# A change to a kernel

A Trainium2 kernel in raw Bass. Each change is traced through the code before it is run; then its result is given, and at the end why.

## The inputs

From the reference program:

~~~python
D_MODEL = 1024
BATCH = 1
SEQ = 256
DEPTH = 2
CHUNK = 64
Q_BLOCK = 128
ROPE_THETA = 10000.0
EPS = 1e-6
HG_HEADS = 4
HG_DIM = 128
HG_WIDTH = HG_HEADS * HG_DIM
AT_HEADS = 8
AT_KV_HEADS = 2
AT_DIM = 64
AT_WIDTH = AT_HEADS * AT_DIM
KV_WIDTH = AT_KV_HEADS * AT_DIM
IDX_HEADS = 4
IDX_DIM = 64
TOPK_MAX = 256
EVEN_IN = 4 * HG_WIDTH + AT_WIDTH + 2 * KV_WIDTH + IDX_HEADS * IDX_DIM + IDX_DIM + IDX_HEADS
MIX_WIDTH = HG_WIDTH + AT_WIDTH
SSM_INNER = 2 * D_MODEL
SSM_HEAD_DIM = 64
SSM_HEADS = SSM_INNER // SSM_HEAD_DIM
SSM_GROUPS = 4
SSM_STATE = 128
SSM_CONV = 4
SSM_CONV_CH = SSM_INNER + 2 * SSM_GROUPS * SSM_STATE
ODD_IN = SSM_INNER + SSM_CONV_CH + SSM_HEADS
MOE_GROUPS = 4
MOE_PER_GROUP = 8
MOE_EXPERTS = MOE_GROUPS * MOE_PER_GROUP
MOE_TOPK = 2
MOE_FF = 512
N_EVEN = (DEPTH + 1) // 2
N_ODD = DEPTH // 2
kernel_name = "hybrid_hgrn2_dsa_mamba2_hmoe"
~~~

## The kernel

This version passes the check below. Parts that the changes do not touch are left out, as marked.

~~~python
import numpy as np
D, S, P = 1024, 256, 128
KT = D // P
NT = S // P
RING = 6
UNIT = 4096
EPS = 1e-6
NEG = -1.0e30
GONE = -3.0e38
MARK = 3.0e38
HG = 4
TOPK = 64
EXPERTS, GROUP, CAP, FF = 32, 4, 32, 512
NGROUPS = EXPERTS // GROUP
ROUNDS = S // CAP
MIX_UNITS = (9, 15)
STEP_UNITS = 3 * GROUP
SSM_H, SSM_G = 32, 4
NL, AHEAD = 5, 3
ORDER = [(0, 0), (0, 1), (1, 0), (1, 1), (1 - 1, 2), (2, 0), (2, 1), (1, 2), (3, 0), (3, 1), (2, 2), (3, 2)]
C_ID, C_M3, C_STRICT, C_ADM, C_CS, C_IOTA, C_THR = 0, 128, 512, 640, 1152, 1280, 1312
C_END = 1320
V_MIX, V_FFN, V_HG, V_LB, V_OD, V_CB, V_CW = 0, 16, 32, 36, 44, 60, 84
E_Q, E_F, E_I, E_G, E_AQ, E_AK, E_AV, E_IQ, E_IK = 0, 512, 1024, 1536, 2048, 2560, 2688, 2816, 3072
BATCHES = [(0, list(range(8))), (1, [0, 1, 4, 5]), (1, [2, 3, 6, 7])]
PE_ORDER = [("level", 0), ("unit", 5), ("score", 0), ("level", 1), ("level", 2), ("unit", 6), ("turn", 0), ("value", 0),
            ("score", 1), ("level", 3), ("level", 4), ("level", 5), ("turn", 1), ("value", 1),
            ("score", 2), ("level", 6), ("level", 7), ("level", 8), ("turn", 2), ("sum", 0), ("value", 2)]
DVE_ORDER = [("level", 0), ("keys", 0), ("mix", 1), ("mix", 2), ("score", 0), ("level", 1), ("mix", 3), ("level", 2), ("mix", 4),
             ("keys", 1), ("value", 0), ("score", 1), ("level", 3), ("mix", 5), ("level", 4), ("mix", 6), ("level", 5), ("mix", 7),
             ("value", 1), ("score", 2), ("level", 6), ("mix", 8), ("level", 7), ("level", 8), ("sum", 0), ("value", 2)]
ACT_ORDER = [("level", 1), ("unit", 5), ("level", 2), ("score", 0), ("level", 3), ("level", 4), ("unit", 6), ("turn", 0),
             ("score", 1), ("level", 5), ("level", 6), ("level", 7), ("turn", 1), ("score", 2), ("level", 8), ("turn", 2)]
# ... lines 34 to 39 stand in the diff
    return (unit + 3 * layer) % RING
def build(nc, A, out):
    import concourse.bass as bass
    from concourse import mybir
    from contextlib import ExitStack
    f32, i32 = mybir.dt.float32, mybir.dt.int32
    ALU, ACT, AX = mybir.AluOpType, mybir.ActivationFunctionType, mybir.AxisListType
    ctx = ExitStack()
    with ctx:
        def sb(name, shape, dt=f32, c=ctx):
            return c.enter_context(nc.sbuf_tensor(name, shape, dt))
        def sem(name):
            return ctx.enter_context(nc.semaphore(name))
        class Chain:
            def __init__(self, eng, s, base=0):
# ... lines 55 to 71 left out
        hT = sb("hT", [P, KT, S])
        vrow = sb("vrow", [96, 256])
        vT = sb("vT", [P, 184])
        wr = sb("wr", [P, 2, KT, 36])
# ... lines 76 to 78 left out
        ident = con[:, C_ID:C_ID + P]
        mask3 = con[:, C_M3:C_M3 + 384]
# ... lines 81 to 85 left out
        bank = [ctx.enter_context(nc.psum_tensor(f"bank{i}", [P, 512], f32)) for i in range(8)]
# ... lines 87 to 90 left out
        with ExitStack() as c:
# ... lines 92 to 94 left out
            tt_ = sb("tt_", [P, 8, S], c=c)
            av = sb("av", [P, NT, P], c=c)
            iw = sb("iw", [P, NT, 4], c=c)
            sc = sb("sc", [P, NT, S], c=c)
            wk = sb("wk", [P, NT, S], c=c)
# ... lines 100 to 102 left out
            qT = sb("qT", [P, HG, S], c=c)
            kk = sb("kk", [P, HG, S], c=c)
            lb_ = sb("lb_", [P, HG, S], c=c)
            bb = sb("bb", [P, HG, S], c=c)
# ... lines 107 to 109 left out
            aX = sb("aX", [P, HG, P], c=c)
            lbv = sb("lbv", [P, 40], c=c)
            qkn = sb("qkn", [P, 2, 64], c=c)
        xe = rb[:, :, :, :].rearrange("p a h d -> p (a h d)").rearrange("p (n h t) -> p n h t", n=2, h=HG)
        ee = ro[:, :, :, :].rearrange("p a h d -> p (a h d)").rearrange("p (n h t) -> p n h t", n=2, h=HG)
        pT = rt[:, 0:2, :].rearrange("p a n -> p (a n)")
        rl = rt[:, :, 0:256]
        with ExitStack() as c:
            zz = sb("zz", [P, NT, 2048], c=c)
            xs = sb("xs", [P, NT, 2048], c=c)
            xd = sb("xd", [P, NT, 2048], c=c)
            bT = sb("bT", [P, SSM_G, S], c=c)
            cT = sb("cT", [P, SSM_G, S], c=c)
            cv = sb("cv", [P, 3, 260], c=c)
            ca = sb("ca", [P, 3, S], c=c)
# ... lines 125 to 136 stand in the diff
            pg = sb("pg", [P, NT, GROUP, 4, CAP], c=c)
            xT = sb("xT", [P, KT, P], c=c)
            pgT = sb("pgT", [P, GROUP, NT, P], c=c)
            sg = sb("sg", [P, 2, P], c=c)
            he = sb("he", [P, 2, P], c=c)
            heT = sb("heT", [P, 2, P], c=c)
            ys = sb("ys", [P, 2, D], c=c)
            rtab = sb("rtab", [P, ROUNDS * NGROUPS, 8], c=c)
            gtab = sb("gtab", [P, ROUNDS * NGROUPS, 8], c=c)
            lg = sb("lg", [P, NT, 36], c=c)
            gp = sb("gp", [P, NT, 16], c=c)
            gr = sb("gr", [P, NT, 16], c=c)
            ep = sb("ep", [P, NT, 40], c=c)
            er = sb("er", [P, NT, 40], c=c)
            m8 = sb("m8", [P, 4, NT, 8], c=c)
# ... lines 152 to 155 left out
        in_con, in_lvl, in_vec = sem("in_con"), sem("in_lvl"), sem("in_vec")
        in_x = [sem(f"in_x{t}") for t in range(NT)]
        in_small, in_rb, in_even, in_odd, vec_ps, vec_ok = sem("in_small"), sem("in_rb"), sem("in_even"), sem("in_odd"), sem("vec_ps"), sem("vec_ok")
        full = [[sem(f"full{l}_{s}") for s in range(RING)] for l in range(2)]
        mixed = [sem(f"mixed{l}") for l in range(2)]
        used = [sem(f"used{l}") for l in range(2)]
        var_ok, root_ok, xn_ok, hT_ps, hT_v, hT_a = (sem(n) for n in ("var_ok", "root_ok", "xn_ok", "hT_ps", "hT_v", "hT_a"))
        sq_ok = sem("sq_ok")
        x_new = sem("x_new")
        dch, ach, pch = sem("dch"), sem("ach"), sem("pch")
        e_out = sem("e_out")
        rot_ok, rot_ps, rot_t = sem("rot_ok"), sem("rot_ps"), sem("rot_t")
        ix_ps, ix_rel, ix_ok, lb_in, lb_ex = sem("ix_ps"), sem("ix_rel"), sem("ix_ok"), sem("lb_in"), sem("lb_ex")
        qk_var, qk_root = sem("qk_var"), sem("qk_root")
        ql_ps, at_max, at_exp, at_tps, at_t, pv_ps, at_o = (sem(n) for n in
            ("ql_ps", "at_max", "at_exp", "at_tps", "at_t", "pv_ps", "at_o"))
        lb_ok, f_lin, f_log, k_ok, b_ok = sem("lb_ok"), sem("f_lin"), sem("f_log"), sem("k_ok"), sem("b_ok")
        ex_in, ex_out, lv_x, lv_ps, lv_ok = sem("ex_in"), sem("ex_out"), sem("lv_x"), sem("lv_ps"), sem("lv_ok")
        ov_ok, ho_ps, ho_var, ho_root, on_ok = sem("ov_ok"), sem("ho_ps"), sem("ho_var"), sem("ho_root"), sem("on_ok")
        mo_ps = [sem(f"mo_ps{l}") for l in range(2)]
        mo_acc = [sem(f"mo_acc{l}") for l in range(2)]
# ... lines 177 to 183 stand in the diff
        names = ("rt_ps", "rt_in", "rt_ex", "rt_sel", "rk_ps", "rt_ok", "s_ok", "pg_ok", "ga_ps", "xt_ok",
                 "pt_ps", "pt_ok", "si_ok", "he_ok", "ht_ps", "ht_ok", "yv_ok", "ya_ok", "scat", "acc", "mdc")
        M = [{n: sem(f"{n}{l}") for n in names} for l in range(2)]
        stored = sem("stored")
        w1v = A["moe_w1"].rearrange("l e (k p) f -> l e p k f", p=P)
        w3v = A["moe_w3"].rearrange("l e (k p) f -> l e p k f", p=P)
        w2v = A["moe_w2"].rearrange("l e (k p) n -> l e p k n", p=P)
        evin = A["ev_w_in"][0].rearrange("(k p) n -> p k n", p=P)
        evout = A["ev_w_out"][0].rearrange("(k p) n -> p k n", p=P)
        odin = A["od_w_in"][0].rearrange("(k p) n -> p k n", p=P)
        odout = A["od_w_out"][0].rearrange("(k p) n -> p k n", p=P)
        EVEN = [(E_AK, 512), (E_IK, 68), (E_AQ, 512), (E_F, 512), (E_Q, 512), (E_I, 512), (E_G, 512)]
        ODD = [(5120, 32), (4096, 512), (4608, 512)] + [(2048 + 512 * u, 512) for u in range(4)] + \
              [(512 * u, 512) for u in range(4)]
        def wslot(layer, unit, n):
            return ring[:, slot_of(layer, unit), 0:(UNIT // 512 if n <= 512 else 4) * n].rearrange("p (k n) -> p k n", n=n)
# ... lines 200 to 203 left out
        def _(sp):
            def load(layer, unit, halves):
                for dst, src in halves:
                    sp.dma_start(dst, src).then_inc(full[layer][slot_of(layer, unit)], 16)
            def in_unit(layer, unit, w, c0, n):
                d = wslot(layer, unit, n)
                load(layer, unit, [(d[:, 4 * h:4 * h + 4, :], w[:, 4 * h:4 * h + 4, c0:c0 + n]) for h in range(2)])
            def out_unit(layer, unit, w, k0):
                d = wslot(layer, unit, 1024)
# ... lines 213 to 236 left out
            for layer in range(2):
                for v in range(MIX_UNITS[layer]):
                    if v >= RING:
                        sp.wait_ge(mixed[layer], v - RING + 1)
                    elif layer == 1:
# ... lines 242 to 253 left out
                for j in range(STEP_UNITS):
                    if j == RING - 1:
                        sp.wait_ge(mo_acc[layer], NT)
                    elif j < RING:
                        sp.wait_ge(mixed[layer], MIX_UNITS[layer] + j - RING + 1)
# ... lines 259 to 272 left out
        def _(pe):
            mm, tr = nc.tensor.matmul, nc.tensor.transpose
            def loaded(layer, unit, extra=0):
                pe.wait_ge(full[layer][slot_of(layer, unit)], full_at(layer, unit) + extra)
            def norm_transposes(n):
                pe.wait_ge(x_new, 4 * n) if n else None
                for t in range(NT):
                    pe.wait_ge(xn_ok, 2 * n + t + 1)
                    for k in range(KT):
                        c0 = 256 * (k % 2) + P * t
                        last = tr(bank[k // 2][:, c0:c0 + P], xn[:, t, P * k:P * k + P], ident)
# ... lines 284 to 288 left out
            def rows_product(layer, unit, n, banks):
                w = wslot(layer, unit, n)
                for t in range(NT):
                    for k in range(KT):
                        last = mm(bank[banks[t]][:, 0:n], hT[:, k, P * t:P * t + P], w[:, k, :], start=(k == 0), stop=(k == KT - 1))
                last.then_inc(mixed[layer], 1)
            def cols_product(layer, unit, banks):
                w = wslot(layer, unit, 512)
                for c in range(4):
                    for k in range(KT):
                        last = mm(bank[banks[c // 2]][:, 256 * (c % 2):256 * (c % 2) + 256], w[:, k, P * c:P * c + P],
                                  hT[:, k, :], start=(k == 0), stop=(k == KT - 1))
                last.then_inc(mixed[layer], 1)
# ... lines 302 to 309 left out
            tr(bank[7][:, 0:84], vrow[0:84, 0:P], ident[0:84, 0:84])
            tr(bank[7][:, 84:180], vrow[0:96, P:2 * P], ident[0:96, 0:96]).then_inc(vec_ps, 1)
            norm_transposes(0)
            hT_ready(0)
            for u in range(4):
                loaded(0, u)
# ... lines 316 to 319 left out
                else:
                    rows_product(0, u, EVEN[u][1], ((0, 1), (2, 3))[u % 2])
            pe.wait_ge(rot_ok, 2)
            pe.wait_ge(vec_ok, 1)
            for s_ in range(8):
                for t in range(NT):
                    src = ro[:, t, 2 * s_:2 * s_ + 2, :].rearrange("p h d -> p (h d)")
                    last = tr(bank[4 + s_ // 2][:, 256 * (s_ % 2) + P * t:256 * (s_ % 2) + P * t + P], src, ident)
                if s_ % 2:
                    last.then_inc(rot_ps, 1)
            loaded(0, 4)
# ... lines 331 to 333 left out
            for t in range(NT):
                n = P * (t + 1)
                for h in range(4):
                    r0 = 64 * (h % 2)
                    last = mm(bank[4 + 2 * t + h % 2][:, n * (h // 2):n * (h // 2) + n], tt_[r0:r0 + 64, 5 + h // 2, P * t:P * t + P],
                              tt_[r0:r0 + 64, 7, 0:n], start=True, stop=True)
                last.then_inc(ix_ps, 1)
            def unit(u):
                loaded(0, u)
                pair_free("unit", u)
                rows_product(0, u, 512, PAIR["unit", u])
            def score(b):
# ... lines 346 to 350 left out
                for m, h in enumerate(heads):
                    r0, o = 64 * (h // 4), m % (len(heads) // 2)
                    last = mm(bank[4 + h // 4][:, n * o:n * o + n], tt_[r0:r0 + 64, h % 4, P * t:P * t + P],
                              tt_[r0:r0 + 64, 4, 0:n], start=True, stop=True)
                last.then_inc(ql_ps, 1)
            def turn(b):
                pe.wait_ge(at_exp, b + 1)
                for j in range(8):
                    last = tr(bank[6 + j // 4][:, P * (j % 4):P * (j % 4) + P], pr[:, P * j:P * j + P], ident)
                    if j % 4 == 3:
                        last.then_inc(at_tps, 1)
            def value(b):
                t, heads = BATCHES[b]
                pe.wait_ge(at_t, 2 * (b + 1))
                for m, h in enumerate(heads):
                    for s_ in range(t + 1):
                        j = m * (t + 1) + s_
                        last = mm(bank[4][:, 64 * m:64 * m + 64], pT[:, P * j:P * j + P], av[:, s_, 64 * (h // 4):64 * (h // 4) + 64],
                                  start=(s_ == 0), stop=(s_ == t))
                last.then_inc(pv_ps, 1)
            def level(v):
# ... lines 372 to 377 left out
                for t in range(NT if v < 8 else 1):
                    for h in range(HG):
                        o = bank[PAIR["level", v][t]][:, P * h:P * h + P]
                        if v == 0:
                            last = mm(o, kk[:, h, P * t:P * t + P], qT[:, h, P * t:P * t + P], start=True, stop=True)
                        else:
                            e, tq = xe[:, v % 2, h, :], t if v < 8 else 1
                            last = mm(o, e[:, P * t:P * t + P], e[:, P * tq:P * tq + P], start=True, stop=True)
                last.then_inc(lv_ps, 1)
            def hgrn_sum(_):
                pe.wait_ge(e_out, 7)
                pe.wait_ge(lv_ok, 9)
                for t in range(NT):
                    for h in range(HG):
                        for s_ in range(t + 1):
                            w = aX[:, h, :] if s_ < t else aT[:, t, h, :]
                            last = mm(bank[2 + t][:, P * h:P * h + P], w, vv[:, s_, P * h:P * h + P], start=(s_ == 0), stop=(s_ == t))
# ... lines 395 to 397 left out
            def out_projection(layer, src, dst, ready, banks_read):
                blocks = OUT_BLOCKS[layer]
                def transposes(u):
                    pe.wait_ge(*ready[u])
                    for b in (2 * u, 2 * u + 1):
                        if b >= 4:
                            pe.wait_ge(mo_t[layer], b - 3)
                        for i in range(2):
                            for t in range(NT):
                                k, c0 = 4 * blocks[u] + 2 * (b % 2) + i, 256 * i + P * t
                                last = tr(bank[4 + b % 4][:, c0:c0 + P], src[:, t, P * k:P * k + P], ident)
                        last.then_inc(mo_ps[layer], 1)
                def product(u):
                    unit = MIX_UNITS[layer] - len(blocks) + u
                    loaded(layer, unit)
                    pe.wait_ge(mo_t[layer], 2 * u + 2)
                    w = wslot(layer, unit, 1024)
                    end = u == len(blocks) - 1
                    for t in range(NT):
                        for k in range(4):
                            for h in range(2):
                                last = mm(bank[2 * t + h][:, :], dst[:, 4 * blocks[u] + k, P * t:P * t + P], w[:, k, 512 * h:512 * h + 512],
# ... lines 420 to 422 left out
                    if not end:
                        last.then_inc(mixed[layer], 1)
# ... lines 425 to 434 left out
            out_projection(0, xn, hT, [(at_o, 3), (on_ok, 1)], (ov_ok, 2))
            def moe(layer, n):
# ... lines 437 to 440 left out
                for t in range(NT):
                    for k in range(KT):
                        last = mm(bank[4][:, 36 * t:36 * t + 36], hT[:, k, P * t:P * t + P], wr[:, layer, k, :], start=(k == 0), stop=(k == KT - 1))
                last.then_inc(m["rt_ps"], 1)
                for a in range(4):
                    mm(bank[a][:, :], zero_b[:, 0:P], zero_b, start=True, stop=False)
                pe.wait_ge(m["rt_sel"], 1)
                for t in range(NT):
                    for s_ in range(t + 1):
                        mm(bank[5][:, 32 * t:32 * t + 32], strict if s_ == t else ones[:, 0:P], s32[:, 0, s_, :], start=(s_ == 0), stop=(s_ == t))
                for s_ in range(NT):
                    last = mm(bank[5][:, 64:96], ones[:, 0:P], s32[:, 0, s_, :], start=(s_ == 0), stop=(s_ == NT - 1))
# ... lines 453 to 456 left out
                with pe.Fori(0, nr * NGROUPS) as i:
                    pe.wait_ge(m["s_ok"], i + 1)
                    for k in range(KT):
                        for t in range(NT):
                            last = mm(bank[6 + k // 4][:, P * (k % 4):P * (k % 4) + P], xn[:, t, P * k:P * k + P],
# ... lines 462 to 464 left out
                    for e in range(GROUP):
                        for t in range(NT):
                            c0 = 256 * (e % 2) + P * t
                            last = tr(bank[4 + e // 2][:, c0:c0 + P], pg[:, t, e, :, :].rearrange("p j c -> p (j c)"), ident)
                    last.then_inc(m["pt_ps"], 1)
                    def up(e):
                        for part in range(2):
                            u = base + 3 * e + part
                            loaded(layer, u, i * 64)
                            w = ring[:, slot_of(layer, u), :].rearrange("p (k w f) -> p k w f", k=4, w=2)
                            for k in range(4):
                                for j in range(4):
                                    last = mm(bank[4 + e % 2][32 * j:32 * j + 32, 0:256], xT[:, 4 * part + k, CAP * e:CAP * e + CAP],
                                              w[:, k, :, P * j:P * j + P], start=(part == 0 and k == 0), stop=(part == 1 and k == 3))
                            last.then_inc(used[layer], 1)
                    def turn(e):
# ... lines 481 to 483 left out
                        tr(bank[6][:, 0:P], he[:, e % 2, :], ident).then_inc(m["ht_ps"], 1)
                    def down(e):
                        u = base + 3 * e + 2
                        loaded(layer, u, i * 64)
# ... lines 488 to 491 left out
                        for h in range(2):
                            for j in range(4):
                                last = mm(bank[6 + h][32 * j:32 * j + 32, :], heT[:, e % 2, CAP * j:CAP * j + CAP],
                                          w[:, j, 512 * h:512 * h + 512], start=True, stop=True)
                        last.then_inc(used[layer], 1)
                    def scatter(e):
                        pe.wait_ge(m["yv_ok"], i * 4 + e + 1)
                        pe.wait_ge(m["ya_ok"], i * 4 + e + 1)
                        for t in range(NT):
                            for h in range(2):
                                last = mm(bank[2 * t + h][:, :], pgT[:, e, t, :], ys[:, e % 2, 512 * h:512 * h + 512], start=False, stop=False)
# ... lines 503 to 509 left out
                for t in range(NT):
                    for h in range(2):
                        last = mm(bank[2 * t + h][:, :], zero_b[:, 0:P], zero_b, start=False, stop=True)
                    last.then_inc(m["acc"], 1)
            moe(0, 1)
            norm_transposes(2)
            hT_ready(2)
            loaded(1, 0)
            w = wslot(1, 0, 32)
            for k in range(KT):
                last = mm(bank[4][0:32, 0:S], w[:, k, :], hT[:, k, :], start=(k == 0), stop=(k == KT - 1))
            last.then_inc(mixed[1], 1)
            def dt_rows():
                pe.wait_ge(dt_ok, 1)
                for t in range(NT):
                    mm(bank[5][:, 64 * t:64 * t + 32], dtT[:, P * t:P * t + P], ident[0:32, 0:32], start=True, stop=True)
                    last = mm(bank[5][:, 64 * t + 32:64 * t + 64], cumT[0:32, P * t:P * t + P], ident[0:32, 0:32], start=True, stop=True)
# ... lines 527 to 539 stand in the diff
                    pe.wait_ge(raw_in, 4 * (u - 2))
                cols_product(1, u, ((2, 3), (0, 1))[u % 2])
                if u == 1:
                    dt_rows()
                if u == 3:
# ... lines 545 to 572 stand in the diff
                l_ = lw[:, h % NL, :]
                mm(bank[b][:, o:o + 64], l_[:, 0:P], xd[:, 0, 64 * h:64 * h + 64], start=True, stop=True)
                mm(bank[b + 1][:, o:o + 64], l_[:, P:2 * P], xd[:, 0, 64 * h:64 * h + 64], start=True, stop=False)
                mm(bank[b + 1][:, o:o + 64], l_[:, 2 * P:3 * P], xd[:, 1, 64 * h:64 * h + 64], start=False, stop=True).then_inc(yy_ps, 1)
            for h in range(4):
                cum_rows(h)
            for h in range(SSM_H):
# ... lines 580 to 585 stand in the diff
        def _(act):
            fn = nc.scalar.activation
            ch = Chain(act, ach)
            act.dma_start(lvl[:, :, :], A["lvl"]).then_inc(in_lvl, 16)
            act.dma_start(qkn[:, 0, :], A["at_q_norm"].to_broadcast([P, 64])).then_inc(in_even, 16)
            act.dma_start(qkn[:, 1, :], A["at_k_norm"].to_broadcast([P, 64])).then_inc(in_even, 16)
            def norm_root(n):
                for t in range(NT):
                    act.wait_ge(var_ok, 2 * n + t + 1)
                    ch.link(fn(st[:, 4 + t:5 + t], st[:, 2 + t:3 + t], ACT.Ln))
                    fn(st[:, 6 + t:7 + t], st[:, 4 + t:5 + t], ACT.Exp, scale=-0.5).then_inc(root_ok, 1)
            def norm_take(n, g0):
                for b in (1, 3):
                    act.wait_ge(hT_ps, 4 * n + b + 1)
                    for k in (2 * b, 2 * b + 1):
                        fn(hT[:, k, :], bank[b][:, 256 * (k % 2):256 * (k % 2) + 256], ACT.Copy, scale=vT[:, g0 + k:g0 + k + 1]).then_inc(hT_a, 1)
            norm_root(0)
            act.wait_ge(lb_in, 1)
            fn(lbv[:, 8:16], lbv[:, 0:8], ACT.Exp).then_inc(lb_ex, 1)
            act.wait_ge(vec_ok, 1)
            norm_take(0, V_MIX)
            act.wait_ge(mixed[0], 1)
            for t in range(NT):
                fn(rb[:, t, 8:10, :], bank[t][:, 0:128], ACT.Copy)
                fn(av[:, t, :], bank[t][:, 128:256], ACT.Copy)
                last = fn(rb[:, t, 10:14, :], bank[t][:, 256:512], ACT.Copy)
            last.then_inc(e_out, 1)
            act.wait_ge(mixed[0], 2)
            for t in range(NT):
                fn(rb[:, t, 14, :], bank[2 + t][:, 0:64], ACT.Copy)
                fn(rb[:, t, 15, :], bank[2 + t][:, 0:64], ACT.Copy)
                last = fn(iw[:, t, :], bank[2 + t][:, 64:68], ACT.Copy)
            last.then_inc(e_out, 1)
            act.wait_ge(mixed[0], 3)
            for t in range(NT):
                last = fn(rb[:, t, 0:8, :].rearrange("p (i v) d -> p v i d", v=2), bank[t][:, :].rearrange("p (v i d) -> p v i d", v=2, i=4), ACT.Copy)
            last.then_inc(e_out, 1)
            act.wait_ge(qk_var, 1)
            ch.link(fn(st[:, 36:56], st[:, 16:36], ACT.Ln))
            fn(st[:, 36:56], st[:, 36:56], ACT.Exp, scale=-0.5).then_inc(qk_root, 1)
            act.wait_ge(mixed[0], 4)
            for c in range(2):
                fn(lb_[:, 2 * c:2 * c + 2, :], bank[2 + c][:, :], ACT.Sigmoid)
                last = fn(kk[:, 2 * c:2 * c + 2, :], bank[2 + c][:, :], ACT.Sigmoid, scale=-1.0)
            last.then_inc(e_out, 1)
            for b in range(4):
                act.wait_ge(rot_ps, b + 1)
                fn(tt_[:, 2 * b:2 * b + 2, :], bank[4 + b][:, :], ACT.Copy).then_inc(rot_t, 1)
            act.wait_ge(mixed[0], 5)
            for c in range(2):
                last = fn(qT[:, 2 * c:2 * c + 2, :], bank[PAIR["unit", 4][c]][:, :], ACT.Copy)
            last.then_inc(e_out, 1)
            act.wait_ge(rot_ok, 2)
            for t in range(NT):
# ... lines 640 to 643 left out
                for r in range(2):
                    last = fn(rl[:, r:4:2, 0:n], bank[4 + 2 * t + r][:, 0:2 * n].rearrange("p (h s) -> p h s", h=2), ACT.Relu)
                last.then_inc(ix_rel, 1)
            act.wait_ge(f_lin, 1)
            fn(lb_[:, :, :], lb_[:, :, :], ACT.Ln).then_inc(f_log, 1)
            def unit(u):
                act.wait_ge(mixed[0], u + 1)
                for t in range(NT):
                    last = fn((vv, gg)[u - 5][:, t, :], bank[PAIR["unit", u][t]][:, :], (ACT.Copy, ACT.Silu)[u - 5])
                last.then_inc(e_out, 1)
            def level(v):
                act.wait_ge(ex_in, v)
                fn(ee[:, v % 2, :, :], ee[:, v % 2, :, :], ACT.Exp).then_inc(ex_out, 1)
            def score(b):
                t, heads = BATCHES[b]
                n = P * (t + 1)
                act.wait_ge(at_max, b + 1)
                for m in range(len(heads)):
                    last = fn(pr[:, n * m:n * m + n], pr[:, n * m:n * m + n], ACT.Exp, bias=sm[:, b, 8 + m:9 + m], accum_out=sm[:, b, 16 + m:17 + m])
                last.then_inc(at_exp, 1)
            def turn(b):
                for j in range(2):
                    act.wait_ge(at_tps, 2 * b + j + 1)
                    fn(pT[:, 512 * j:512 * j + 512], bank[6 + j][:, :], ACT.Copy).then_inc(at_t, 1)
            for kind, n in ACT_ORDER:
                {"level": level, "unit": unit, "score": score, "turn": turn}[kind](n)
# ... lines 670 to 677 stand in the diff
                        g = gain(k)
# ... lines 679 to 685 stand in the diff
                norm_take(n, V_FFN + 8 * layer)
                act.wait_ge(m["rt_in"], 2)
                fn(arg[:, :, :], arg[:, :, :], ACT.Exp).then_inc(m["rt_ex"], 1)
                act.wait_ge(m["rt_ok"], 1)
                nr = act.value_load(rounds[0:1, layer:layer + 1], min_val=1, max_val=ROUNDS)
                with act.Fori(0, nr * NGROUPS) as i:
                    act.wait_ge(m["pt_ps"], i + 1)
                    for b in range(2):
                        fn(pgT[:, 2 * b:2 * b + 2, :, :], bank[4 + b][:, :], ACT.Copy).then_inc(m["pt_ok"], 1)
                    def silu(e):
                        act.wait_ge(used[layer], i * STEP_UNITS + finished(e, 1))
                        fn(sg[:, e % 2, :], bank[4 + e % 2][:, 0:P], ACT.Silu).then_inc(m["si_ok"], 1)
                    def take(e):
                        act.wait_ge(used[layer], i * STEP_UNITS + finished(e, 2))
                        if e >= 2:
                            act.wait_ge(m["scat"], i * 4 + e - 1)
                        fn(ys[:, e % 2, 512:1024], bank[7][:, :], ACT.Copy).then_inc(m["ya_ok"], 1)
# ... lines 703 to 707 left out
            act.dma_start(dsk[:, :], A["od_D"].to_broadcast([P, SSM_H])).then_inc(in_odd, 16)
# ... lines 709 to 711 left out
            fn(dts[:, 2:3], dts[:, 1:2], ACT.Exp).then_inc(al_ex, 1)
            act.wait_ge(dt_b, 1)
            fn(dtmp[:, 2, :], dtmp[:, 1, :], ACT.Exp).then_inc(dt_e, 1)
            act.wait_ge(dt_b, 2)
            fn(dtmp[:, 4, :], dtmp[:, 3, :], ACT.Ln).then_inc(dt_l, 1)
            def raw(c):
                u, q = 1 + c // 4, c % 4
                act.wait_ge(mixed[1], u + 1)
                if c >= 3:
                    act.wait_ge(cv_ok, c - 2)
                b = ((2, 3), (0, 1))[u % 2][q // 2]
                fn(cv[:, c % 3, 3:259], bank[b][:, 256 * (q % 2):256 * (q % 2) + 256], ACT.Copy).then_inc(raw_in, 1)
            def conv_silu(c):
                act.wait_ge(cv_ok, c + 1)
                if c >= 16:
                    act.wait_ge(xs_ps, (c - 8) // 4 - 1)
                dst = bT[:, c, :] if c < 4 else cT[:, c - 4, :] if c < 8 else xsT[:, c % 8, :]
                fn(dst, ca[:, c % 3, :], ACT.Silu).then_inc(act_ok, 1)
            for c in range(24):
                raw(c)
# ... lines 732 to 742 stand in the diff
                ch.link(fn(st[:, a:a + 2], st[:, a - 20:a - 18], ACT.Ln))
                fn(st[:, a:a + 2], st[:, a:a + 2], ACT.Exp, scale=-0.5).then_inc(o_root, 1)
# ... lines 745 to 754 stand in the diff
            g = nc.gpsimd
            ch = Chain(pool, pch)
            for l in range(2):
                pool.dma_start(wr[:, l, :, 0:4], A["moe_wg"][l].rearrange("(k p) n -> p k n", p=P)).then_inc(in_small, 16)
                pool.dma_start(wr[:, l, :, 4:36], A["moe_we"][l].rearrange("(k p) n -> p k n", p=P)).then_inc(in_small, 16)
                pool.dma_start(br[:, l, 0:4], A["moe_bg"][l:l + 1, :].to_broadcast([P, 4])).then_inc(in_rb, 16)
                pool.dma_start(br[:, l, 4:36], A["moe_be"][l:l + 1, :].to_broadcast([P, 32])).then_inc(in_rb, 16)
            pool.wait_ge(b_ok, 1)
            pool.wait_ge(rot_ps, 4)
            for v in range(1, 9):
                if v >= 3:
                    pool.wait_ge(lv_x, v - 2)
                b_, e_ = halves(bb[:, :, :], v), halves(ee[:, v % 2, :, :], v)
                ref = b_[:, :, 0, half(v) - 1:half(v)].to_broadcast([P, b_.shape[1], half(v)])
# ... lines 769 to 771 left out
        def _(dve):
# ... lines 773 to 775 left out
            bc = lambda a, shape: a.to_broadcast(shape)
# ... lines 777 to 791 left out
            def norm_take(n, g0):
                for b in (0, 2):
                    dve.wait_ge(hT_ps, 4 * n + b + 1)
                    for k in (2 * b, 2 * b + 1):
                        ts(hT[:, k, :], bank[b][:, 256 * (k % 2):256 * (k % 2) + 256], vT[:, g0 + k:g0 + k + 1], None, ALU.mult).then_inc(hT_v, 1)
# ... lines 797 to 886 left out
            def take_level(v):
# ... lines 888 to 892 left out
                for t in range(NT):
                    ins = v_.copy_predicated(aT[:, t, :, :], lvl[:, v:v + 1, :].to_broadcast([P, HG, P]),
# ... lines 895 to 917 left out
            def value(b):
# ... lines 919 to 923 left out
                dst = xn[:, t, 512:1024].rearrange("p (v h d) -> p v h d", v=2, h=4)[:, :, heads[0]:heads[0] + nh // 2, :]
                tt(dst, bank[4][:, 0:64 * nh].rearrange("p (v h d) -> p v h d", v=2, h=nh // 2),
# ... lines 926 to 1039 left out
            ch.put(v_.memset(cumT[:, :], 0.0))
# ... lines 1041 to 1044 left out
            dve.wait_ge(mixed[1], 1)
            ch.link(ts(dtmp[:, 0, :], bank[4][0:32, 0:S], dts[:, 0:1], None, ALU.add))
# ... lines 1047 to 1061 left out
            ch.link(tt(dtT[:, :], dtmp[:, 6, :], dtmp[:, 4, :], ALU.add))
            ch.link(ts(dtmp[:, 7, :], dtT[:, :], dts[:, 3:4], None, ALU.mult))
            v_.tensor_tensor_scan(cumT[0:32, :], ones[0:32, :], dtmp[:, 7, :], 0.0, ALU.mult, ALU.add).then_inc(dt_ok, 1)
            def conv(c):
                dve.wait_ge(raw_in, c + 1)
                if c >= 3:
                    dve.wait_ge(act_ok, c - 2)
                src, dst = cv[:, c % 3, :], ca[:, c % 3, :]
                w = lambda j: vT[:, V_CW + 24 * j + ct(c):V_CW + 24 * j + ct(c) + 1]
                ch.link(ts(dst, src[:, 3:259], w(3), vT[:, V_CB + ct(c):V_CB + ct(c) + 1], ALU.mult, ALU.add))
                ch.link(stt(dst, src[:, 2:258], w(2), dst, ALU.mult, ALU.add))
                ch.link(stt(dst, src[:, 1:257], w(1), dst, ALU.mult, ALU.add))
                stt(dst, src[:, 0:256], w(0), dst, ALU.mult, ALU.add).then_inc(cv_ok, 1)
            def ct(c):
# ... lines 1076 to 1084 stand in the diff
                    tt(xs[:, t, 512 * u:512 * u + 512].rearrange("p (h d) -> p h d", h=8), src,
                       bc(dsk[:, 8 * u:8 * u + 8].unsqueeze(2), [P, 8, 64]), ALU.mult).then_inc(xs_ok, 1)
            for c in range(24):
                conv(c)
                if c == 3:
                    dve.wait_ge(dn_ps, 1)
                    v_.tensor_copy(dnat[:, :, :, :], bank[5][:, 0:128].rearrange("p (a w h) -> p a w h", a=2, w=2)).then_inc(dn_ok, 1)
                    dve.wait_ge(dn_ok, 1)
                if c in (15, 19, 23):
                    xs_take(c // 4 - 3)
            xs_take(3)
# ... lines 1096 to 1120 stand in the diff
                    ch.put(v_.tensor_tensor_reduce(out=zz[:, t, 512 * g:512 * g + 512], in0=xs[:, t, 512 * g:512 * g + 512],
                                                   in1=xs[:, t, 512 * g:512 * g + 512], scale=1.0, scalar=0.0, op0=ALU.mult, op1=ALU.add,
                                                   accum_out=st[:, 24 + 2 * g + t:25 + 2 * g + t]))
                ch.wait()
                ts(st[:, 16 + 2 * g:18 + 2 * g], st[:, 24 + 2 * g:26 + 2 * g], 1.0 / 512, EPS, ALU.mult, ALU.add).then_inc(o_var, 1)
            def y_norm(g):
                a = 2 * g
                dve.wait_ge(o_root, g + 1)
                newton(st[:, 44 + a:46 + a], st[:, 36 + a:38 + a], st[:, 16 + a:18 + a], st[:, 52 + a:54 + a])
                for t in range(NT):
                    yv = xs[:, t, 512 * g:512 * g + 512]
                    ts(yv, yv, st[:, 44 + a + t:45 + a + t], None, ALU.mult).then_inc(yn_ok, 1)
            for h in range(AHEAD):
                decay(h)
            for h in range(SSM_H):
# ... lines 1136 to 1146 stand in the diff
_INPUTS = ["x", "mix_norm", "ffn_norm", "ev_w_in", "hg_lb_logits", "hg_out_norm", "at_q_norm", "at_k_norm", "ev_w_out", "od_w_in",
           "od_conv_w", "od_conv_b", "od_dt_bias", "od_A_log", "od_D", "od_out_norm", "od_w_out", "moe_wg", "moe_bg", "moe_we",
           "moe_be", "moe_w1", "moe_w3", "moe_w2"]
def constants():
    p = np.arange(P)
    con = np.zeros((P, C_END), np.float32)
    con[:, C_ID:C_ID + P] = np.eye(P)
    upto = (p[:, None] <= p[None, :]).astype(np.float32)
    con[:, C_M3:C_M3 + 384] = np.concatenate([upto, np.ones((P, P)), upto], 1)
    con[:, C_STRICT:C_STRICT + P] = p[:, None] < p[None, :]
    for t in range(NT):
        q_chunk, k_chunk = (P * t + p) // 64, np.arange(S) // 64
        con[:, C_ADM + S * t:C_ADM + S * (t + 1)] = np.where(k_chunk[None, :] <= q_chunk[:, None], 0.0, NEG)
        inv = np.exp(np.float32(-np.log(10000.0)) * np.arange(32, dtype=np.float32) / np.float32(32)).astype(np.float32)
        ang = (P * t + p).astype(np.float32)[:, None] * inv[None, :]
# ... lines 1162 to 1172 left out
def kernel(**inputs):
# ... lines 1174 to 1183 left out
    out = nc.dram_tensor("out", (1, S, D), mybir.dt.float32, kind="ExternalOutput").ap()
# ... lines 1185 to 1187 left out
~~~

## The check

Each version is built for the chip and then run in the instruction-level simulator with its race detector on. The run must end, and the outputs must be finite and agree with the reference within bounds. A version can fail by a data race, a semaphore race, a deadlock, NaN or inf, wrong values, a read of memory that it has not written, or a refusal by the build. The simulator fills memory that was never written with NaN and refuses most reads of bytes that still belong to an earlier tile.

## Change 1, to the kernel above

~~~diff
--- before.py
+++ after.py
@@ -34,6 +34,11 @@
 OUT_BLOCKS = [[1, 0], [0, 1, 2, 3]]
 PAIRED = [("unit", 3), ("unit", 4)] + [x for x in PE_ORDER if x[0] in ("level", "unit")]
 PAIR = {x: ((2, 3), (0, 1))[n % 2] for n, x in enumerate(PAIRED)}
+XS_BANKS = [(4, 5), (6, 7), (4, 5), (0, 1)]
+CB_BANKS = (4, 5, 2, 3)
+Z_STEPS, Z_FIRST = 2048 // 512 * NT * KT, 10
+def z_head(j):
+    return max((KT * (j + 1) - Z_FIRST + 1) // 2 - 1 + AHEAD, 0)
 def finished(expert, part):
     return ORDER.index((expert, part)) + 1
 def slot_of(layer, unit):
@@ -125,12 +130,12 @@
             dts = sb("dts", [32, 8], c=c)
             dnat = sb("dnat", [P, NT, 2, 32], c=c)
             dsk = sb("dsk", [P, 32], c=c)
+            cbm = sb("cbm", [P, SSM_G, 3 * P], c=c)
             cumT = sb("cumT", [P, S], c=c)
             dtT = sb("dtT", [32, S], c=c)
         dtmp = zz[0:32, 0, :].rearrange("p (n t) -> p n t", n=8)
         xsT = xn[:, :, :].rearrange("p a d -> p (a d)").rearrange("p (n t) -> p n t", n=8)
         lw = xn[:, :, :].rearrange("p a d -> p (a d)")[:, 0:384 * NL].rearrange("p (n t) -> p n t", n=NL)
-        cbm = hT[:, :, :].rearrange("p k t -> p (k t)")[:, 0:1536].rearrange("p (g t) -> p g t", g=SSM_G)
         yT = xd[:, :, :].rearrange("p a d -> p (a d)").rearrange("p (k t) -> p k t", k=16)
         with ExitStack() as c:
             sel = sb("sel", [P, 8, CAP], c=c)
@@ -177,7 +182,7 @@
         mo_t = [sem(f"mo_t{l}") for l in range(2)]
         mp_ok = [sem(f"mp_ok{l}") for l in range(2)]
         dt_b, dt_e, dt_l, dt_ok, dn_ps, dn_ok = (sem(n) for n in ("dt_b", "dt_e", "dt_l", "dt_ok", "dn_ps", "dn_ok"))
-        raw_in, cv_ok, act_ok, xs_ps, xs_ok, z_ok = (sem(n) for n in ("raw_in", "cv_ok", "act_ok", "xs_ps", "xs_ok", "z_ok"))
+        raw_in, cv_ok, act_ok, xs_ps, xs_ok, z_ps, z_ok = (sem(n) for n in ("raw_in", "cv_ok", "act_ok", "xs_ps", "xs_ok", "z_ps", "z_ok"))
         cb_ps, cb_ok, cu_ps, cu_ok, lx_ok, lm_ok, yy_ps, yy_ok = (sem(n) for n in
             ("cb_ps", "cb_ok", "cu_ps", "cu_ok", "lx_ok", "lm_ok", "yy_ps", "yy_ok"))
         o_var, o_root, yn_ok, al_in, al_ex = sem("o_var"), sem("o_root"), sem("yn_ok"), sem("al_in"), sem("al_ex")
@@ -527,13 +532,27 @@
                 last.then_inc(dn_ps, 1)
             def xs_rows(u):
                 pe.wait_ge(act_ok, 8 + 4 * u + 4)
-                pb = (4, 5) if u % 2 == 0 else (6, 7)
-                if u >= 2:
-                    pe.wait_ge(xs_ok, 2 * (u - 1))
+                if u == 2:
+                    pe.wait_ge(xs_ok, 2)
+                if u == 3:
+                    pe.wait_ge(raw_in, 20)
                 for t in range(NT):
                     for c in range(4):
-                        last = tr(bank[pb[t]][:, P * c:P * c + P], xsT[:, (4 * u + c) % 8, P * t:P * t + P], ident)
+                        last = tr(bank[XS_BANKS[u][t]][:, P * c:P * c + P], xsT[:, (4 * u + c) % 8, P * t:P * t + P], ident)
                 last.then_inc(xs_ps, 1)
+            def z_product(n):
+                u, t, k = n // (NT * KT), n // KT % NT, n % KT
+                if k == 0:
+                    if t == 0:
+                        loaded(1, 7 + u)
+                    if u:
+                        pe.wait_ge(z_ok, 2 * u - 1 + t)
+                    elif t == 0:
+                        pe.wait_ge(xs_ok, 4)
+                w = wslot(1, 7 + u, 512)
+                last = mm(bank[6 + t][:, :], hT[:, k, P * t:P * t + P], w[:, k, :], start=(k == 0), stop=(k == KT - 1))
+                if k == KT - 1:
+                    last.then_inc(*((z_ps, 1) if t == 0 else (mixed[1], 1)))
             for u in range(1, 7):
                 loaded(1, u)
                 if u >= 3:
@@ -545,28 +564,27 @@
                     pe.wait_ge(dn_ok, 1)
                 if u >= 4:
                     xs_rows(u - 4)
-            for u in range(7, 11):
-                loaded(1, u)
-                pe.wait_ge(raw_in, 4 * min(u - 2, 6))
-                if u >= 9:
-                    pe.wait_ge(z_ok, 2 * (u - 8))
-                rows_product(1, u, 512, ((2, 3), (0, 1))[u % 2])
-                if u == 7:
-                    xs_rows(3)
-            pe.wait_ge(xs_ok, 8)
+            for n in range(Z_FIRST):
+                z_product(n)
+            xs_rows(3)
+            pe.wait_ge(raw_in, 24)
+            pe.wait_ge(xs_ok, 6)
             for g in range(SSM_G):
-                mm(bank[4 + g][:, 0:S], bT[:, g, 0:P], cT[:, g, :], start=True, stop=True)
-                mm(bank[4 + g][:, S:S + P], bT[:, g, P:S], cT[:, g, P:S], start=True, stop=True).then_inc(cb_ps, 1)
-            pe.wait_ge(z_ok, 8)
+                b = CB_BANKS[g]
+                mm(bank[b][:, 0:S], bT[:, g, 0:P], cT[:, g, :], start=True, stop=True)
+                mm(bank[b][:, S:S + P], bT[:, g, P:S], cT[:, g, P:S], start=True, stop=True).then_inc(cb_ps, 1)
             def cum_rows(h):
                 if h >= 4:
                     pe.wait_ge(cu_ok, h - 3)
                 else:
                     pe.wait_ge(cb_ok, 4)
-                mm(bank[4 + h % 4][:, 0:S], ident[:, h:h + 1].to_broadcast([P, P]), cumT[:, :], start=True, stop=True).then_inc(cu_ps, 1)
+                c0 = S * (h % 2)
+                mm(bank[4 + h % 4 // 2][:, c0:c0 + S], ident[:, h:h + 1].to_broadcast([P, P]), cumT[:, :], start=True, stop=True).then_inc(cu_ps, 1)
             def y_head(h):
                 g, o = h // 8, 64 * (h % 8)
                 pe.wait_ge(lm_ok, h + 1)
+                if h == 0:
+                    pe.wait_ge(xs_ok, 8)
                 if h % 8 == 0 and g >= 2:
                     pe.wait_ge(yy_ok, 2 * (g - 1))
                 b = 2 * (g % 2)
@@ -580,6 +598,8 @@
                 y_head(h)
                 if h + 4 < SSM_H:
                     cum_rows(h + 4)
+                for n in range(Z_FIRST + 2 * h, min(Z_FIRST + 2 * h + 2, Z_STEPS)):
+                    z_product(n)
             out_projection(1, xs, yT, [(yn_ok, 2 * g + 2) for g in range(SSM_G)], (yy_ok, 8))
             moe(1, 3)
         @block.scalar
@@ -670,8 +690,8 @@
             act.wait_ge(ho_var, 1)
             ch.link(fn(st[:, 36:44], st[:, 16:24], ACT.Ln))
             fn(st[:, 36:44], st[:, 36:44], ACT.Exp, scale=-0.5).then_inc(ho_root, 1)
-            def out_take(layer, kts, dst, gain):
-                for b in range(kts // 2):
+            def out_take(layer, parts, dst, gain):
+                for b in parts:
                     act.wait_ge(mo_ps[layer], b + 1)
                     for i in range(2):
                         k = 4 * OUT_BLOCKS[layer][b // 2] + 2 * (b % 2) + i
@@ -679,7 +699,7 @@
                         last = fn(dst[:, k, :], bank[4 + b % 4][:, 256 * i:256 * i + 256], ACT.Copy,
                                   scale=1.0 if g is None else vT[:, g:g + 1])
                     last.then_inc(mo_t[layer], 1)
-            out_take(0, 8, hT, lambda k: V_HG + k if k < 4 else None)
+            out_take(0, range(4), hT, lambda k: V_HG + k if k < 4 else None)
             def moe(layer, n):
                 m = M[layer]
                 norm_root(n)
@@ -732,11 +752,10 @@
                 if c:
                     conv_silu(c - 1)
             conv_silu(23)
-            for u in range(4):
-                act.wait_ge(mixed[1], 8 + u)
-                for t in range(NT):
-                    b = ((2, 3), (0, 1))[(u + 7) % 2][t]
-                    fn(zz[:, t, 512 * u:512 * u + 512], bank[b][:, :], ACT.Silu).then_inc(z_ok, 1)
+            def z_take(j):
+                u, t = j // 2, j % 2
+                act.wait_ge(*((z_ps, u + 1) if t == 0 else (mixed[1], 8 + u)))
+                fn(zz[:, t, 512 * u:512 * u + 512], bank[6 + t][:, :], ACT.Silu).then_inc(z_ok, 1)
             def y_root(g):
                 act.wait_ge(o_var, g + 1)
                 a = 36 + 2 * g
@@ -745,10 +764,14 @@
             for h in range(SSM_H):
                 act.wait_ge(cu_ok, h + 1)
                 fn(lw[:, h % NL, :], lw[:, h % NL, :], ACT.Exp).then_inc(lx_ok, 1)
-                if h % 8 == 5 and h > 8:
+                for j in range(2 * SSM_G):
+                    if h == z_head(j):
+                        z_take(j)
+                if h % 8 == 6 and h > 8:
                     y_root(h // 8 - 1)
+            out_take(1, range(4), yT, lambda k: V_OD + k)
             y_root(SSM_G - 1)
-            out_take(1, 16, yT, lambda k: V_OD + k)
+            out_take(1, range(4, 8), yT, lambda k: V_OD + k)
             moe(1, 3)
         @block.gpsimd
         def _(pool):
@@ -1076,9 +1099,8 @@
                 return 16 + c if c < 8 else c - 8
             def xs_take(u):
                 dve.wait_ge(xs_ps, u + 1)
-                pb = (4, 5) if u % 2 == 0 else (6, 7)
-                for t in range(NT):
-                    src = bank[pb[t]][:, :].rearrange("p (h d) -> p h d", h=8)
+                for t in range(NT):
+                    src = bank[XS_BANKS[u][t]][:, :].rearrange("p (h d) -> p h d", h=8)
                     ch.put(tt(xd[:, t, 512 * u:512 * u + 512].rearrange("p (h d) -> p h d", h=8), src,
                               bc(dnat[:, t, 0, 8 * u:8 * u + 8].unsqueeze(2), [P, 8, 64]), ALU.mult))
                     ch.wait()
@@ -1096,25 +1118,27 @@
             dve.wait_ge(xs_ok, 8)
             for g in range(SSM_G):
                 dve.wait_ge(cb_ps, g + 1)
-                tt(cbm[:, g, :], bank[4 + g][:, 0:384], mask3, ALU.mult).then_inc(cb_ok, 1)
+                tt(cbm[:, g, :], bank[CB_BANKS[g]][:, 0:384], mask3, ALU.mult).then_inc(cb_ok, 1)
             dve.wait_ge(cb_ok, 4)
             def decay(h):
                 dve.wait_ge(cu_ps, h + 1)
                 if h >= NL:
                     dve.wait_ge(yy_ps, h - NL + 1)
-                l_, b = lw[:, h % NL, :], bank[4 + h % 4]
+                l_, b = lw[:, h % NL, :], bank[4 + h % 4 // 2][:, S * (h % 2):S * (h % 2) + S]
                 ch.put(ts(l_[:, 0:S], b[:, 0:S], dnat[:, 0, 1, h:h + 1], 0.0, ALU.subtract, ALU.min))
                 ch.wait()
                 ts(l_[:, S:S + P], b[:, P:S], dnat[:, 1, 1, h:h + 1], 0.0, ALU.subtract, ALU.min).then_inc(cu_ok, 1)
             def weigh(h):
                 dve.wait_ge(lx_ok, h + 1)
                 tt(lw[:, h % NL, :], lw[:, h % NL, :], cbm[:, h // 8, :], ALU.mult).then_inc(lm_ok, 1)
-            def y_take(g):
+            def y_add(g):
                 dve.wait_ge(yy_ps, 8 * g + 8)
                 for t in range(NT):
                     yv = xs[:, t, 512 * g:512 * g + 512]
                     tt(yv, yv, bank[2 * (g % 2) + t][:, :], ALU.add).then_inc(yy_ok, 1)
+            def y_gate(g):
                 dve.wait_ge(yy_ok, 2 * g + 2)
+                dve.wait_ge(z_ok, 2 * g + 2)
                 yv = xs[:, :, 512 * g:512 * g + 512]
                 ch.link(tt(yv, yv, zz[:, :, 512 * g:512 * g + 512], ALU.mult))
                 for t in range(NT):
@@ -1136,11 +1160,10 @@
                 weigh(h)
                 if h + AHEAD < SSM_H:
                     decay(h + AHEAD)
-                if h % 8 == 1 and h > 8:
-                    y_take(h // 8 - 1)
-                if h % 8 == 4 and h > 8:
-                    y_norm(h // 8 - 1)
-            y_take(SSM_G - 1)
+                if h > 8:
+                    {1: y_add, 2: y_gate, 5: y_norm}.get(h % 8, lambda g: None)(h // 8 - 1)
+            y_add(SSM_G - 1)
+            y_gate(SSM_G - 1)
             y_norm(SSM_G - 1)
             residual(2, mo_acc[1])
             moe(1, 3)
~~~

### Trace

1. The diff, hunk by hunk.
- Header: XS_BANKS, CB_BANKS, Z_STEPS = 4·2·8 = 64, Z_FIRST = 10, z_head(j).
- Allocation: cbm leaves hT and becomes its own [P,4,384] tensor; cumT and dtT shift.
- Semaphores: z_ps added.
- PE: xs_rows takes new banks and waits; z_product(n) writes banks 6 and 7; xs_rows(3) moves; cb uses banks 4, 5, 2, 3; cum_rows uses banks 4 and 5 by halves; y_head(0) waits xs_ok 8; z steps are spread among heads.
- ACT: out_take takes a range; z_take(j) runs inside the head loop; y_root moves to h%8==6; out_take(1) is split.
- DVE: xs_take, cb take and decay use the new banks; y_take splits into y_add and y_gate with a z_ok wait.

2. Space. cbm adds 4·384·4 = 6144 B. The SSM scope is zz, xs, xd 49152; bT, cT 8192; cv 3120; ca 3072; dts, dnat, dsk 672; cbm 6144; cumT, dtT 2048: 72400 B. Printed members of the first scope: tt_ 8192, av 1024, iw 32, sc and wk 4096, qT/kk/lb_/bb 16384, aX 2048, lbv and qkn 672, or 32448 B. Its omitted lines probably hold rb, ro, rt (8192 each by their views), vv, gg, aT and pr (4096 each), which would bring it to 73408 B. The placement is not printed, so this is support, not proof; nothing printed shows an overflow.

3. Does cbm need an initial value, and does hT stay intact? DVE writes cbm[:, g, :] for g 0..3, cb_ok reaches 4, and only then does `weigh` read it on the same engine after `dve.wait_ge(cb_ok, 4)`. hT is still read by z_product through head 26, and the old alias would have been overwritten under it; the separate buffer closes that.

4. Banks for xs_rows. u=2 rewrites 4,5 after xs_ok 2, when xs_take(0) is over. u=3 uses 0,1, last filled by unit 5 and read by raw(16..19); `pe.wait_ge(raw_in, 20)` closes it. act_ok 24 covers xsT slots 4..7. z n=0 writes bank 6 after xs_ok 4, so xs_take(1) has left 6,7.

5. cb on banks 4,5 needs xs_take(2), given by xs_ok 6; banks 2,3 need raw(20..23), given by raw_in 24. y_head group 0 writes 0,1 after xs_ok 8, group 1 writes 2,3 after cb_ok 4 (waited in cum_rows). Closed.

6. z counts. mixed[1] is 7 after unit 6; z t=1 ends raise it to 8..11. z_take(j) waits z_ps u+1 or mixed 8+u, the same numbers. z_head for j=0..7 is 1, 5, 9, 13, 17, 21, 25, 29, all below 32, so all eight run. SP needs mixed values up to 11, still reached.

7. Can this wait cycle close? z_take(j≥1) at ACT h=4j+1 needs step 8j+7, done by PE after head 4j-2; that head needs lx_ok 4j-1, already given. First: z_take(0) needs step 7, inside the first ten. Middle: n=24 follows head 7 and waits z_ok 2, given at ACT h=5. Last: n=56 follows head 23, waits z_ok 6, given at ACT h=21. y_gate(0) at DVE h=10 needs z_ok 2; y_gate(3) needs z_ok 8 from h=29. No cycle.

8. y_norm(0) at DVE h=13 waits o_root 1; y_root(0) is at ACT h=14 and needs cu_ok 15, from decay(14) at DVE h=11. Before it, z_take(3) needs head 10, weighed before h=13. y_norm(2) at h=29 needs ACT h=30, hence decay(30) at DVE h=27. No cycle here either.

9. out_take(1, range(4)) writes yT slots 0..7, which is xd[:,0,:], read by heads. mo_ps[1] comes from transposes issued after head 31, and the Trainium skill's TensorE page says matmuls complete in program order. It precedes y_root(3), but transposes(0) and (1) need yn_ok 2 and 4 only. Banks 6,7 there follow z_take(7): head 31 needs lx_ok 32, which ACT gives after z_take(7) in its FIFO. Closed for the printed lines; part of out_projection is left out.

10. cum_rows. Old bank: 4+h%4, one per head. New: `bank[4 + h % 4 // 2]`, columns `c0 = S * (h % 2)`. Heads 0,1 share bank 4; heads 2,3 share bank 5. Bytes of heads h and h+4 are guarded by `cu_ok, h - 3`. Does anything keep PE off the bank while DVE reads its other half?

11. First trips. PE issues cum_rows(0) to bank 4 columns 0..255 with cu_ps=1, then cum_rows(1) to bank 4 columns 256..511, whose only wait is cb_ok 4, already met. DVE decay(0) waits only `cu_ps, h + 1` = 1, then reads bank 4 columns 0..255. No semaphore orders that read with the write of cum_rows(1). Likewise decay(2) waits cu_ps 3 against cum_rows(3) on bank 5.

12. Middle trip. Does the lag of AHEAD=3 close later pairs? Even h=0: cum_rows(4) follows y_head(0), which needs lm_ok 1, after decay(1) is done; DVE's next is decay(3) on bank 5. Closed. Odd h=1: y_head(1) needs lm_ok 2; then cum_rows(5) waits cu_ok 2 and writes bank 4 columns 256..511. DVE after weigh(1) runs decay(4), waiting cu_ps 5, already possible from cum_rows(4), and reads bank 4 columns 0..255. Nothing orders the two. The last such trip is h=27: cum_rows(31) writes bank 5 while decay(30) reads bank 5.

13. Do disjoint columns excuse it? All 128 partitions are touched by both. The Trainium skill's PSUM page says TensorE writing and VectorE reading one bank and quadrant at once raises PSUM_COLLISION, disjoint columns included, and asks for guarding by bank. The other double use in the change, z on banks 6 and 7, keeps one writer or reader per bank.

14. Weighing. Space, deadlock, values and initial writes close on the printed lines. The unordered pair of steps 11 and 12 is present from head 0 and repeats on odd heads, so a bank-level detector should report it first. The remaining doubt is whether the detector works by bank or only by bytes, since the bytes are disjoint and the values would be right. Forecast: a PSUM bank conflict between cum_rows and decay.

Verdict before the run: it fails with a data race (chance of passing: 30 in 100).

### Result

The version failed with a data race.

~~~text
PsumBankConflict: PSUM bank conflict (core 0): DVE READ(bank4) and the earlier PE WRITE(bank4) both use PSUM bank 4, partitions 0-31, and nothing orders them: the earlier instruction is PE instruction #2327 and engine DVE is only synchronized with PE instructions through #2326.
Prior Instruction I-1553 :  PE Matmult wait:S[cb_ok]>=4 out=[dt.float32@bank4_set+256:[[512, 128], [1, 256]]] in=[dt.float32@cumT_set:[[256, 128], [1, 256]], dt.float32@con_set+1:[[1320, 128], [0, 128]]] start_tensor_calc=True stop_tensor_calc=True tile_size=(128, 128) tile_position=(0, 0)  update:S[cu_ps]++1
Current Instruction I-3770 : DVE TensorScalarPtr wait:S[cu_ps]>=1 out=[dt.float32@xn_set:[[2048, 128], [1, 256]]] in=[dt.float32@bank4_set:[[512, 128], [1, 256]], dt.float32@dnat_set+32:[[128, 128], [1, 1]], 0] op0=AluOpType.subtract reverse0=False op1=AluOpType.min reverse1=False apply_transpose=False is_tensor_scalar_addr=False is_scalar_tensor_tensor=False is_tensor_tensor_scan=False negate_second_output=False  update:S[dch]++1
~~~

## Trying a fix

Step 11 found it: the PE write at bank4+256 is `cum_rows(1)` and the DVE read is `decay(0)`, released by cu_ps>=1. A repair must cover step 12 too. One head per bank, reused after `cu_ok, h - 1`, keeps banks 6 and 7 for z.

~~~diff
--- before.py
+++ after.py
@@ -575,10 +575,9 @@
                 mm(bank[b][:, S:S + P], bT[:, g, P:S], cT[:, g, P:S], start=True, stop=True).then_inc(cb_ps, 1)
             def cum_rows(h):
-                if h >= 4:
-                    pe.wait_ge(cu_ok, h - 3)
+                if h >= 2:
+                    pe.wait_ge(cu_ok, h - 1)
                 else:
                     pe.wait_ge(cb_ok, 4)
-                c0 = S * (h % 2)
-                mm(bank[4 + h % 4 // 2][:, c0:c0 + S], ident[:, h:h + 1].to_broadcast([P, P]), cumT[:, :], start=True, stop=True).then_inc(cu_ps, 1)
+                mm(bank[4 + h % 2][:, 0:S], ident[:, h:h + 1].to_broadcast([P, P]), cumT[:, :], start=True, stop=True).then_inc(cu_ps, 1)
             def y_head(h):
                 g, o = h // 8, 64 * (h % 8)
@@ -1125,5 +1124,5 @@
                 if h >= NL:
                     dve.wait_ge(yy_ps, h - NL + 1)
-                l_, b = lw[:, h % NL, :], bank[4 + h % 4 // 2][:, S * (h % 2):S * (h % 2) + S]
+                l_, b = lw[:, h % NL, :], bank[4 + h % 2]
                 ch.put(ts(l_[:, 0:S], b[:, 0:S], dnat[:, 0, 1, h:h + 1], 0.0, ALU.subtract, ALU.min))
                 ch.wait()
~~~

Bank 4 + h % 2 is rewritten only after `decay(h - 2)`, its previous reader. In the prologue heads 2 and 3 wait for cu_ok 1 and 2, which `decay(0)` and `decay(1)` give without PE's later work. Afterwards `y_head(h)` already implies cu_ok h+3, exactly what `cum_rows(h + 4)` needs, so no cycle appears. The risk left is a second fault hidden behind the first, in the z interleaving or the left-out part of `out_projection`. Chance of passing: 86 in 100.

The patched version passed the check.

The pass bears out one head per bank, and with it the z, cb and xs schedule in the simulator; the patched version was not run on a chip. The patch cures the fault: no write to bank 4 or 5 can meet a decay read there. It gives up part of the lead at the start, since `cum_rows(2)` and `cum_rows(3)` now wait for `decay(0)` and `decay(1)`. The printed lines show no second place to mend.

## Why change 1 failed

The deciding rule is guarding by bank and quadrant rather than by columns, from the Trainium skill's PSUM page. The kernel before the change used `bank[4 + h % 4]`, one bank per head, with reuse guarded by `cu_ok, h - 3`, so no two neighbouring heads met in one bank.

By that page a chip would be harmed as well if the accesses overlap: PSUM_COLLISION even at disjoint columns, with colliding reads mostly wrong.

The trace in hindsight. Step 11 decided it, naming the pair of the message, and step 13 supplied the rule. Step 6 is false in "SP needs mixed values up to 11": the printed waits are `MIX_UNITS[layer] + j - RING + 1` for j = 0..4, that is 10..14, and 14 is reached by 11 plus the three non-final output products. Step 2 guessed sizes from left-out allocations, and step 9 leaned on an out_projection partly left out. The result settles the doubt of step 14: for two engines in one PSUM bank and quadrant, the detector works by bank, not by bytes. The later pairs of step 12 were not reached in the failing run; the patched version puts the two heads of each pair in different banks. It keeps the z, cb and xs schedule, so the closures of steps 3 to 9, apart from that count, are consistent with its pass in the simulator.

To carry over. When a change packs tiles that had a PSUM bank each into halves of one bank, check that every write of one half is ordered, in either direction, with every read of the other half by another engine, at the first fill and at each reuse. Disjoint columns do not separate the accesses of two engines to one bank and quadrant; different quadrants or different banks do.
